# A change to a kernel

A Trainium2 kernel in raw Bass for eight cores. Each change is traced through the code before it is run; then its result is given, and at the end why.

## The inputs

From the reference program:

~~~python
D_MODEL = 1024
BATCH = 16
SEQ = 2048
DEPTH = 1
GLA_HEADS = 4
GLA_DK = D_MODEL // 2
GLA_DV = D_MODEL
GLA_HK = GLA_DK // GLA_HEADS
GLA_HV = GLA_DV // GLA_HEADS
GLA_RANK = 16
GLA_TAU = 16.0
GLA_CHUNK = 64
LOG_DECAY_FLOOR = -1.25
GMLP_WIDTH = D_MODEL
GMLP_GROUPS = 8
GMLP_GC = GMLP_WIDTH // GMLP_GROUPS
GMLP_CHUNK = 128
EPS = 1e-6
IN_SPLITS = (GLA_DK, GLA_DK, GLA_DV, GLA_DV, GLA_RANK, GLA_RANK,
             GMLP_WIDTH, GMLP_WIDTH, GMLP_WIDTH, D_MODEL, D_MODEL)
IN_WIDTH = sum(IN_SPLITS)
def setup_inputs(seed: int = 0) -> dict:
    key = jax.random.key(seed)
    ks = jax.random.split(key, 20)
    D = D_MODEL
    nrm = lambda k, shape, s: jax.random.normal(k, shape, dtype=jnp.float32) * s
    return {
        'x': nrm(ks[0], (BATCH, SEQ, D), 1.0),
        'c': nrm(ks[1], (BATCH, D), 1.0),
        'norm_g': 1.0 + nrm(ks[2], (DEPTH, D), 0.02),
        'w_ada': nrm(ks[3], (DEPTH, D, 3 * D), 0.5 * D ** -0.5),
        'b_ada': nrm(ks[4], (DEPTH, 3 * D), 0.02),
        'w_in': nrm(ks[5], (DEPTH, D, IN_WIDTH), D ** -0.5),
        'alpha_fw_w': nrm(ks[6], (DEPTH, GLA_RANK, GLA_DK), GLA_RANK ** -0.5),
        'alpha_fw_b': nrm(ks[7], (DEPTH, GLA_DK), 0.1),
        'alpha_bw_w': nrm(ks[8], (DEPTH, GLA_RANK, GLA_DK), GLA_RANK ** -0.5),
        'alpha_bw_b': nrm(ks[9], (DEPTH, GLA_DK), 0.1),
        'gla_norm_g': 1.0 + nrm(ks[10], (DEPTH, GLA_HEADS, GLA_HV), 0.02),
        'gmlp_ln_g': 1.0 + nrm(ks[11], (DEPTH, GMLP_WIDTH), 0.02),
        'gmlp_ln_b': nrm(ks[12], (DEPTH, GMLP_WIDTH), 0.02),
        'gmlp_ws': nrm(ks[13], (DEPTH, GMLP_GROUPS, GMLP_CHUNK, GMLP_CHUNK), GMLP_CHUNK ** -0.5),
        'gmlp_bs': 1.0 + nrm(ks[14], (DEPTH, GMLP_GROUPS, GMLP_CHUNK), 0.02),
        'w_br_gla': nrm(ks[15], (DEPTH, GLA_DV, D), GLA_DV ** -0.5),
        'w_br_gmlp': nrm(ks[16], (DEPTH, GMLP_WIDTH, D), GMLP_WIDTH ** -0.5),
        'w_out': nrm(ks[17], (DEPTH, D, D), D ** -0.5),
        'final_g': 1.0 + nrm(ks[18], (D,), 0.02),
    }
~~~

## The kernel

This version passes the check below. Parts that the changes do not touch are left out, as marked.

~~~python
from contextlib import ExitStack
import math
import numpy as np
import concourse.bass as bass
import concourse.mybir as mybir
from concourse.bass_utils import run_bass_kernel_spmd
F32 = mybir.dt.float32
BF16 = mybir.dt.bfloat16
I32 = mybir.dt.int32
AF = mybir.ActivationFunctionType
ALU = mybir.AluOpType
NCORES = 8
D = 1024
SEQ = 2048
NSEQ = 2
ST = 256
NST = NSEQ * SEQ // ST
PER = SEQ // ST
# ... lines 19 to 21 left out
C_Q, C_K, C_V, C_ZG, C_RAF, C_RAB, C_U, C_VS, C_ZM, C_MGLA, C_MGMLP = (
    0, 512, 1024, 2048, 3072, 3088, 3104, 4128, 5152, 6176, 7200)
H = (slice(0, 512), slice(512, 1024))
# ... lines 25 to 28 left out
def build_program():
    nc = bass.Bass("TRN2", target_bir_lowering=False)
    def din(name, shape, dt=F32):
        return nc.dram_tensor(name, list(shape), dt, kind="ExternalInput").ap()
# ... lines 33 to 44 left out
    w_brg = din("w_br_gla", [D, D])
    w_brm = din("w_br_gmlp", [D, D])
    w_out = din("w_out", [D, D])
# ... lines 48 to 53 left out
    out = nc.dram_tensor("out", [NSEQ * SEQ, D], F32, kind="ExternalOutput").ap()
    hts = nc.dram_tensor("s_hts", [NST, 128, 8 * ST], BF16, kind="Internal").ap()
    vsc = nc.dram_tensor("s_v", [NST, 128, 2 * D], BF16, kind="Internal").ap()
# ... lines 57 to 63 stand in the diff
    with ExitStack() as top:
        def sem(name):
            return top.enter_context(nc.semaphore(name))
        def sems(prefix, names):
            return [sem(prefix + n) for n in names.split()]
        def sb(stack, name, shape, dtype, n=None):
            if n is None:
                return stack.enter_context(nc.sbuf_tensor(name, list(shape), dtype))
            return [stack.enter_context(nc.sbuf_tensor("%s_%d" % (name, i), list(shape), dtype)) for i in range(n)]
        def flat(t):
            return t[:].rearrange("p a b -> p (a b)")
        P = [top.enter_context(nc.psum_tensor("ps%d" % i, [128, 1024], F32)) for i in range(4)]
        PB = [p[:, :].bitcast(BF16) for p in P]
        class Own:
            def __init__(self, s):
                self.sem, self.n = s, 0
            def mark(self, ins):
                ins.then_inc(self.sem, 1)
                self.n += 1
        own_a, own_d, own_p = Own(sem("act_own")), Own(sem("dve_own")), Own(sem("pool_own"))
        Wvs, Wu, Wv, Wzm, Wqk, Wst = [sb(top, "W%d" % i, [128, 8, 1024], BF16) for i in range(6)]
# ... lines 85 to 87 left out
        gngT = sb(top, "gngT", [128, 8], F32)
# ... lines 89 to 91 left out
        BB = sb(top, "BB", [128, 8, 128], F32)
        lngT = sb(top, "lngT", [128, 8], F32)
        G1T = sb(top, "G1T", [128, 8, NSEQ], F32)
# ... lines 95 to 101 stand in the diff
                                                  "wa_mm m_row m_t m_tr b_rs b_in b_wsb b_bb m_alpha m_msk")
        wa_ld = [sem("wa_ld%d" % i) for i in range(4)]
        x_ld = [sem("x_ld%d" % i) for i in range(2)]
        def st1(q):
            return q // PER, (q // PER) * PER + PER - 1 - q % PER
        def xrows(g, k):
            return x[g * ST + k * 128:g * ST + (k + 1) * 128, :]
        xn = sb(top, "xn", [128, 2, D], BF16)
        ss = sb(top, "ss", [128, 2], F32, 2)
        hT = sb(top, "hT", [128, 8, ST], BF16, 2)
        RA4 = sb(top, "RA4", [98, ST], BF16)
        L = [sb(top, "L" + dn, [128, 16, 65], F32) for dn in "fb"]
        C = [sb(top, "C" + dn, [128, 16, 65], F32) for dn in "fb"]
# ... lines 115 to 118 left out
        T = sb(top, "T", [128, D], F32)
        Sb = sb(top, "Sb", [128, D], BF16, 2)
        G = sb(top, "G", [128, D], F32, 2)
        st = sb(top, "st", [128, 2, 12], F32)
        mv = sb(top, "mv", [128, 2, 2], F32)
        vsn = sb(top, "vsn", [128, 2, D], BF16)
        gu = sb(top, "gu", [128, 2, D], F32)
        prodT = sb(top, "prodT", [128, 2, D], BF16)
# ... lines 127 to 133 stand in the diff
        lnbT = sb(top, "lnbT", [128, 8], F32)
        lorow = sb(top, "lorow", [98, 1], F32)
        i2 = sb(top, "i2", [2, 2], F32)
        wa = [flat(w).bitcast(F32)[:, k * 2 * D:(k + 1) * 2 * D] for w in (Wst, Wqk) for k in range(2)]
        mod = flat(gu)[0:2, :]
        bada2 = flat(qk).bitcast(F32)[0:2, :]
        A4 = [flat(prodT).bitcast(F32)[0:98, dn * 512:(dn + 1) * 512] for dn in range(2)]
        ws32 = T[:].rearrange("p (a b) -> p a b", a=8)
        msk32 = flat(ktok).bitcast(F32)
        ones32 = Sb[0][:].bitcast(F32)[:, 0:128]
        (p_ra, p_vs, p_kt, p_zf, p_zb, p_kv, p_u, p_v, p_zm, p_h, p_sg, p_q, p_k, p_gt) = sems(
            "p_", "ra vs kt zf zb kv u v zm h sg q k gt")
        (a_ss, a_vs, a_kt, a_ex, a_ln, a_s, a_u, a_lr, a_E, a_eg, a_zm, a_v) = sems(
# ... lines 147 to 172 stand in the diff
        sz = [flat(BB), flat(C[1])[:, 0:D]]
        og = [flat(wsT), mask65[:, 0:D]]
# ... lines 175 to 188 stand in the diff
        def q_of(g):
            return g // PER * PER + PER - 1 - g % PER
        def load_h(e, s):
# ... lines 192 to 198 left out
            e.dma_start(out=flat(hT[s % 2]), in_=hts[s]).then_inc(ld_h[s % 2], 16)
        def load_pr(e, s):
            e.wait_ge(st_pr, 16 * (q_of(s) + 1))
# ... lines 202 to 205 left out
            e.dma_start(out=flat(prodT2[s % 2]), in_=prs[s]).then_inc(ld_pr[s % 2], 16)
        def load_qk(e, s):
            e.wait_ge(st_qk, 16 * (q_of(s) + 1))
# ... lines 209 to 215 stand in the diff
            e.wait_ge(st_v[q % 2], 16 * (q // 2 + 1))
            if s >= 1:
                e.wait_ge(r_o, 2 * s)
# ... lines 219 to 222 left out
            e.dma_start(out=flat(vb2), in_=vsc[s]).then_inc(ld_v, 16)
        def load_sb(e, s):
# ... lines 225 to 228 left out
            for k in range(2):
                if (2 * s + k) % (2 * PER) != 2 * PER - 1:
# ... lines 231 to 233 left out
        def sp_setup(e):
            e.dma_start(out=scT[:], in_=cT[:, :, :]).then_inc(ld_sc, 16)
            for kc in range(8):
                if kc >= 4:
                    e.wait_ge(wa_mm, kc - 3)
# ... lines 239 to 245 stand in the diff
                    for dn in range(2):
                        e.dma_start(out=A4[dn], in_=A4_d[dn][:, :]).then_inc(ld_a4, 16)
                    e.dma_start(out=lorow[:], in_=lo_d[:, :]).then_inc(ld_a4, 16)
            e.dma_start(out=ws32, in_=wsT_d[:, :, :]).then_inc(b_in, 16)
            e.dma_start(out=flat(BB), in_=bs_d[0:1, :].broadcast_to([128, D])).then_inc(b_in, 16)
            e.dma_start(out=lnbT[:], in_=lnbT_d[:, :]).then_inc(b_in, 16)
            e.dma_start(out=lngT[:], in_=lngT_d[:, :]).then_inc(b_in, 16)
            e.dma_start(out=gngT[:], in_=gngT_d[:, :]).then_inc(b_in, 16)
            e.dma_start(out=msk32, in_=mskb_d[:, :]).then_inc(m_msk, 16)
        def sp_phase1(e):
# ... lines 256 to 262 stand in the diff
                e.dma_start(out=sbs[2 * st1(q)[1] + 1 - k], in_=Sb[(n - 1) % 2][:]).then_inc(st_sb[(n - 1) % 2], 16)
            def gate_load(kc):
                e.dma_start(out=stage[:, kc % 3, :], in_=w_ada[kc * 128:(kc + 1) * 128, 2 * D:3 * D]
                            ).then_inc(ld_ga[kc % 3], 16)
# ... lines 267 to 272 stand in the diff
            x_load(1)
            ht_store(0)
            for s in range(NST + 1):
                q = s - 1
                if q >= 0:
                    g = st1(q)[1]
                    if q % PER:
                        sb_store(q, 0)
                    e.wait_ge(d_kf, q + 1)
                    e.dma_start(out=qks[g], in_=flat(qk)).then_inc(st_qk, 16)
                if s + 2 < NST:
                    e.wait_ge(d_xn, s + 2)
                    x_load(s + 2)
                if s == NST - 1:
# ... lines 287 to 292 stand in the diff
                    e.wait_ge(p_u, 2 * NST)
                    w_load(Wu, W_MM, W_MM)
                if s == GATE_S - 1:
                    for kc in range(3):
                        gate_load(kc)
                    e.dma_start(out=grow, in_=b_ada[0:1, 2 * D:3 * D].broadcast_to([2, D])).then_inc(ld_bg, 16)
                if s == GATE_S:
                    for kc in range(3, 8):
                        e.wait_ge(p_gt, kc - 2)
                        gate_load(kc)
                    e.wait_ge(d_gt, 1)
# ... lines 304 to 313 stand in the diff
                    w_load(Wzm, W_BG, W_BG)
                    load_v(e, 0)
                    load_sb(e, 0)
                if s < NST:
                    g = st1(s)[1]
                    e.wait_ge(a_v, 2 * s + 2)
                    e.dma_start(out=vsc[g], in_=flat(vb[s % 2])).then_inc(st_v[s % 2], 16)
                if s == NST - 1:
                    e.wait_ge(p_v, 2 * NST)
                    w_load(Wv, W_BM, W_BM)
                if s < NST:
# ... lines 325 to 337 stand in the diff
                    if s + 1 < NST:
                        load_h(e, s + 1)
                        load_pr(e, s + 1)
                    for k in range(2):
# ... lines 342 to 362 stand in the diff
        def pool_setup(e):
            e.dma_start(out=ident[:], in_=ident_d[:, :]).then_inc(ld_id, 16)
            e.dma_start(out=mask65[:], in_=scan_d[0:1, :].broadcast_to([128, 1040])).then_inc(ld_id, 16)
            for blk in range(3):
                e.dma_start(out=Wra[:, :, 32 * blk:32 * blk + 32],
                            in_=w_in_v[:, :, C_RAF:C_RAF + 32]).then_inc(ld_wra, 16)
            e.memset(RA4[96:98, :], -1.0).then_inc(g_init, 1)
            e.wait_ge(g_init, 1)
            for dn in range(2):
                e.memset(flat(L[dn]), 0.0).then_inc(g_init, 1)
            e.memset(ones32, 1.0).then_inc(g_init, 1)
            e.memset(zero[:], 0.0).then_inc(g_init, 1)
            e.wait_ge(wa_ld[2], 32)
            for w, c0, s in ((Wvs, C_VS, ld_wvs), (Wu, C_U, ld_wu), (Wv, C_V, ld_wv), (Wzm, C_ZM, ld_wzm),
# ... lines 377 to 420 stand in the diff
                e.wait_ge(wa_ld[kc % 4], 16 * (kc // 4 + 1))
                for n in range(4):
                    ins = e.matmul(P[n // 2][0:2, H[n % 2]], lhsT=scT[:, kc, :], rhs=wa[kc % 4][:, n * 512:(n + 1) * 512],
                                   start=(kc == 0), stop=(kc == 7), skip_group_check=True)
                ins.then_inc(wa_mm, 1)
        def pe_mod(e):
            e.wait_ge(ld_c, 48)
            e.wait_ge(m_row, 2)
# ... lines 429 to 431 left out
            ins.then_inc(m_t, 1)
        def pe_rowsum(e):
            e.wait_ge(b_in, 80)
            e.wait_ge(g_init, 4)
            e.wait_ge(m_tr, 2)
# ... lines 437 to 439 left out
            ins.then_inc(b_rs, 1)
# ... lines 441 to 453 left out
        def pe_phase1(e):
# ... lines 455 to 489 left out
            for s in range(NST):
# ... lines 491 to 557 left out
                if s < NST:
# ... lines 559 to 561 left out
                    if s == 0:
                        e.wait_ge(b_wsb, 1)
                    sg(d, 0)
                    if s == 0:
                        e.wait_ge(ld_wqk, 16)
                    e.wait_ge(a_zm, 2 * s + 1)
                    fm(b, Wqk, h, 0).then_inc(p_q, 1)
                    if q >= 0 and has_kv(q, 1):
                        e.wait_ge(d_T, n_kv(q))
                    else:
                        e.wait_ge(a_v, 2 * s + 1)
# ... lines 573 to 578 stand in the diff
            def tm(pr, W, h, k):
                for n in range(2):
                    for kc in range(8):
                        ins = e.matmul(P[pr][:, H[n]], lhsT=h[:, kc, k * 128:(k + 1) * 128], rhs=W[:, kc, H[n]],
                                       start=(kc == 0), stop=(kc == 7))
                return ins
            def fm(pr, W, h, c0):
                for m in range(4):
                    for kc in range(8):
                        ins = e.matmul(P[pr][:, m * ST:(m + 1) * ST],
                                       lhsT=W[:, kc, c0 + m * 128:c0 + (m + 1) * 128], rhs=h[:, kc, :],
# ... lines 590 to 625 left out
            for s in range(NST + 1):
# ... lines 627 to 643 left out
                elif s < NST:
                    e.wait_ge(ld_qk, 16 * (s + 1))
                    e.wait_ge(v_bg, 2 * j + 1)
                    attn(a, 0)
                    e.wait_ge(v_bg, 2 * j + 2)
                    attn(c, 1)
                    e.wait_ge(v_bm, 2 * j + 1)
                    trans_kf()
                    e.wait_ge(ld_h[s % 2], 16 * (s // 2 + 1))
                    e.wait_ge(v_bm, 2 * j + 2)
                    tm(b, Wst, h, 0).then_inc(r_zg, 1)
                if s < NST:
# ... lines 656 to 658 left out
                    e.wait_ge(v_cp, 2 * s + 1)
                    e.wait_ge(ld_sb, 16 * (2 * (s + 1) - (s + 1) // PER))
                    gla_out(s, 0)
# ... lines 662 to 669 stand in the diff
                        e.wait_ge(v_bg, 2 * j + 2)
                    e.wait_ge(v_mrg, 2 * j + 2)
                    tm(c, Wqk, mrgT, 0).then_inc(r_wo, 1)
                if s < NST:
                    if has_kv(s, 1):
                        e.wait_ge(v_T, n_state(s, 0) + 1)
                        kv(s, 1)
                    e.wait_ge(v_cp, 2 * s + 2)
                    e.wait_ge(b_zg, 2 * s + 1)
                    gla_out(s, 1)
                if j >= 0:
                    if s < NST:
                        e.wait_ge(v_T, n_kv(s))
                    else:
                        e.wait_ge(v_bm, 2 * j + 1)
                    tm(d, Wqk, mrgT, 1).then_inc(r_wo, 1)
                if s < NST:
                    if j >= 0:
                        e.wait_ge(v_wo, 2 * j + 1)
                    tm(c, Wst, h, 1).then_inc(r_zg, 1)
                    if s == 0:
                        e.wait_ge(ld_w2[W_ML], 16)
                    e.wait_ge(v_og, 2 * s + 1)
# ... lines 693 to 715 left out
                    e.wait_ge(b_mm, 2 * s + 1)
                    fm(c, Wzm, ogT, 512).then_inc(r_bg, 1)
                    if s == 0:
                        e.wait_ge(ld_w2[W_BM], 16)
                    e.wait_ge(ld_pr[s % 2], 16 * (s // 2 + 1))
                    e.wait_ge(b_mm, 2 * s + 2)
                    fm(d, Wv, prodT2[s % 2], 0).then_inc(r_bm, 1)
                    fm(b, Wv, prodT2[s % 2], 512).then_inc(r_bm, 1)
        def act_setup(e):
            e.wait_ge(ld_sc, 16)
            e.activation(out=scT[:], in_=scT[:], func=AF.Silu).then_inc(sc_rdy, 1)
        def act_phase1(e):
            def state(q, k):
# ... lines 729 to 732 left out
                e.activation(out=Sb[(n - 1) % 2][:], in_=T[:], func=AF.Copy).then_inc(a_s, 1)
            def sumsq(q):
                if q >= 1:
# ... lines 736 to 742 stand in the diff
                e.wait_ge(own_a.sem, own_a.n)
                e.activation(out=ss[q % 2][:], in_=ss[q % 2][:], func=AF.Exp, scale=-0.5).then_inc(a_ss, 1)
            def gelu_vs(s, k):
                e.wait_ge(p_vs, 2 * s + k + 1)
                if s >= 1:
                    e.wait_ge(d_sg, 2 * (s - 1) + k + 1)
                e.activation(out=G[k][:], in_=P[b][:, :], func=AF.Gelu).then_inc(a_vs, 1)
            def gelu_u(s, n):
                e.wait_ge(p_u, 2 * s + n + 1)
                if s >= 1:
                    e.wait_ge(d_sg, 2 * (s - 1) + n + 1)
                e.activation(out=gu[:, n, :], in_=P[(d, a)[n]][:, :], func=AF.Gelu).then_inc(a_u, 1)
# ... lines 755 to 760 left out
            def decays(s, dn):
                lo, sg_ = dir_off[dn]
                e.wait_ge(d_sc, 2 * s + dn + 1)
                src = C[dn][:, :, lo:lo + 64]
# ... lines 765 to 771 left out
            for s in range(NST + 1):
# ... lines 773 to 806 left out
                if s < NST:
# ... lines 808 to 812 left out
                    own_a.mark(e.activation(out=mv[:, :, 1], in_=mv[:, :, 1], func=AF.Ln, bias=EPS))
                    e.wait_ge(own_a.sem, own_a.n)
                    e.activation(out=mv[:, :, 1], in_=mv[:, :, 1], func=AF.Exp, scale=-0.5).then_inc(a_lr, 1)
                    decays(s, 0)
                    decays(s, 1)
                    g = st1(s)[1]
                    e.activation(out=egf[:, g, :], in_=tot[0][:], func=AF.Exp)
                    e.activation(out=egb[:, g, :], in_=tot[1][:], func=AF.Exp).then_inc(a_eg, 1)
                    for n in range(2):
# ... lines 822 to 827 stand in the diff
                e.wait_ge(r_at, 2 * s + k + 1)
                if s >= 1:
# ... lines 830 to 833 left out
            def silu_zg(s, k):
                e.wait_ge(r_zg, 2 * s + k + 1)
                if s >= 1:
                    e.wait_ge(v_og, 2 * (s - 1) + k + 1)
                else:
                    e.wait_ge(d_sg, 2 * NST)
                    e.wait_ge(d_kb, NST)
                e.activation(out=sz[k][:], in_=P[(b, c)[k]][:, :], func=AF.Silu).then_inc(b_zg, 1)
            def state(s, k):
                n = n_state(s, k)
                e.wait_ge(v_Ts, n)
                if 2 * s + k >= 2:
                    e.wait_ge(r_o, 2 * s + k - 1)
                else:
                    e.wait_ge(st_sb[0], 16 * (PER * 2 - 1))
                    e.wait_ge(st_sb[1], 16 * (PER * 2 - 1))
# ... lines 850 to 852 left out
            def sumsq_o(s, k):
# ... lines 854 to 859 left out
                for h4 in range(4):
                    own_a.mark(e.activation(out=og[k][:, h4 * 256:(h4 + 1) * 256],
                                            in_=P[(a, b)[k]][:, h4 * 256:(h4 + 1) * 256], func=AF.Square,
                                            accum_out=sso[:, 4 * k + h4:4 * k + h4 + 1]))
            for s in range(NST + 1):
                j = s - 1
                if s < NST:
# ... lines 867 to 873 left out
                    e.activation(out=flat(ktok), in_=PB[d][:, 0:1024], func=AF.Copy).then_inc(b_kt, 1)
# ... lines 875 to 878 left out
                    e.wait_ge(own_a.sem, own_a.n)
                    own_a.mark(e.activation(out=sso[:], in_=sso[:], func=AF.Ln, scale=1.0 / 256, bias=EPS))
                    e.wait_ge(own_a.sem, own_a.n)
                    e.activation(out=sso[:], in_=sso[:], func=AF.Exp, scale=-0.5).then_inc(b_ro, 1)
                    if s + 1 < NST and (s + 1) % PER:
                        state(s + 1, 0)
                    silu_zg(s, 1)
# ... lines 886 to 896 stand in the diff
                        e.wait_ge(r_ml, 2 * s + n + 1)
                        if s >= 1:
                            e.wait_ge(v_mrg, 2 * (s - 1) + n + 1)
# ... lines 900 to 902 left out
                        e.activation(out=tl[n][:], in_=P[(a, d)[n]][:, :], func=AF.Tanh, scale=0.5).then_inc(b_ml, 1)
# ... lines 904 to 908 left out
                    e.activation(out=flat(ogT), in_=PB[b][:, :], func=AF.Copy).then_inc(b_ot, 1)
                    for n in range(2):
# ... lines 911 to 916 stand in the diff
                    own_a.mark(e.activation(out=ssx[:], in_=ssx[:], func=AF.Ln, scale=1.0 / D, bias=EPS))
                    e.wait_ge(own_a.sem, own_a.n)
                    e.activation(out=ssx[:], in_=ssx[:], func=AF.Exp, scale=-0.5).then_inc(b_rx, 1)
        def dve_setup(e):
            e.wait_ge(ld_a4, 48)
            for dn in range(2):
                own_d.mark(e.tensor_copy(out=alpha4[dn][0:98, :], in_=A4[dn]))
            e.wait_ge(own_d.sem, own_d.n)
            for dn in range(2):
                e.tensor_tensor(out=alpha4[dn][64:96, :], in0=A4[dn][64:96, :], in1=alpha4[dn][64:96, :],
                                op=ALU.subtract).then_inc(m_alpha, 1)
                e.scalar_tensor_tensor(out=alpha4[dn][96:98, :], in0=alpha4[dn][96:98, :],
                                       scalar=lorow[96:98, 0:1], in1=A4[dn][96:98, :], op0=ALU.mult,
                                       op1=ALU.subtract).then_inc(m_alpha, 1)
        def dve_mod(e):
            e.wait_ge(ld_c, 48)
            e.wait_ge(wa_mm, 8)
            for n in range(2):
                e.tensor_tensor(out=mod[:, n * 1024:(n + 1) * 1024], in0=P[n][0:2, :],
                                in1=bada2[:, n * 1024:(n + 1) * 1024], op=ALU.add).then_inc(m_row, 1)
            e.wait_ge(m_t, 1)
# ... lines 938 to 951 left out
        def dve_phase1(e):
# ... lines 953 to 969 left out
            def mults(s, kinds, pr):
                for kind, dn, ex, sm in kinds:
                    ins = e.tensor_tensor(out=qk[:, kind, :].rearrange("p (m t) -> p m t", t=64),
# ... lines 973 to 975 left out
            def decay(s, dn):
# ... lines 977 to 982 left out
                e.wait_ge(own_d.sem, own_d.n)
# ... lines 984 to 986 left out
                e.wait_ge(own_d.sem, own_d.n)
                lo = dir_off[dn][0]
                first = C[dn][:].rearrange("p (m two) t -> p m two t", two=2)[:, :, 0, lo:lo + 64]
                e.tensor_tensor(out=first, in0=first,
                                in1=tot[dn][:].rearrange("p (m two) -> p m two", two=2)[:, :, 0:1].broadcast_to(
                                    [128, 8, 64]), op=ALU.subtract).then_inc(d_sc, 1)
            def stats(s, k):
# ... lines 994 to 996 left out
                for n in range(2):
                    own_d.mark(e.bn_stats(out=st[:, k, 6 * n:6 * n + 6], in_=G[k][:, H[n]]))
                e.wait_ge(own_d.sem, own_d.n)
                e.bn_aggr(out=mv[:, k, :], in_=st[:, k, :]).then_inc(d_bn, 1)
            def norm_x(q):
                e.wait_ge(a_ss, q + 1)
# ... lines 1003 to 1009 stand in the diff
                seq = st1(q)[0]
                e.wait_ge(p_h, q + 1)
# ... lines 1012 to 1014 left out
                for kc in range(8):
                    ins = e.tensor_scalar(out=hT[q % 2][:, kc, :], in0=PB[d][:, kc * ST:(kc + 1) * ST],
                                          scalar1=G1T[:, kc, seq:seq + 1], scalar2=SHT[:, kc, seq:seq + 1],
                                          op0=ALU.mult, op1=ALU.add)
                ins.then_inc(d_h, 1)
            def gu_zm(s, n):
                e.wait_ge(a_zm, 2 * s + n + 1)
                e.wait_ge(a_u, 2 * s + n + 1)
                e.tensor_tensor(out=gu[:, n, :], in0=gu[:, n, :], in1=G[n][:], op=ALU.mult).then_inc(d_gz, 1)
            def gating(s, n):
                e.wait_ge(p_sg, 2 * s + n + 1)
                e.wait_ge(d_gz, 2 * s + n + 1)
                for g4 in range(4):
                    m = 4 * n + g4
                    gv = G[n][:, g4 * ST:(g4 + 1) * ST].rearrange("p (k t) -> p k t", t=128)
                    ins = e.scalar_tensor_tensor(
# ... lines 1031 to 1102 left out
        def dve_phase2(e):
            def copy_b(s, k):
                e.wait_ge(b_A, 2 * s + k + 1)
                e.copy_predicated(out=A[k][:], mask=mskb[:], data=P[(a, c)[k]][:, 512:1024]).then_inc(v_cp, 1)
            def scale_T(s, k):
# ... lines 1108 to 1113 left out
                ins.then_inc(v_Ts, 1)
            def add_T(s, k):
# ... lines 1116 to 1120 left out
                if s % PER == 0 and k == 0:
                    e.tensor_copy(out=T[:], in_=P[d][:, :]).then_inc(v_T, 1)
                else:
                    e.tensor_tensor(out=T[:], in0=P[d][:, :], in1=T[:], op=ALU.add).then_inc(v_T, 1)
                e.wait_ge(v_T, n_state(s, k) + 1)
            def residual(j, k):
# ... lines 1127 to 1133 stand in the diff
                if s >= 1:
                    e.wait_ge(r_ot, s)
                for h4 in range(4):
                    hc = slice(h4 * 256, (h4 + 1) * 256)
                    ins = e.scalar_tensor_tensor(out=og[k][:, hc], in0=P[(a, b)[k]][:, hc],
                                                 scalar=sso[:, 4 * k + h4:4 * k + h4 + 1], in1=sz[k][:, hc],
                                                 op0=ALU.mult, op1=ALU.mult)
                ins.then_inc(v_og, 1)
            def merge(s, n):
                e.wait_ge(r_bm, 2 * s + n + 1)
                e.wait_ge(b_mm, 2 * s + n + 1)
                e.scalar_tensor_tensor(out=tmm[n][:], in0=tmm[n][:], scalar=1.0, in1=P[(d, b)[n]][:, :],
                                       op0=ALU.add, op1=ALU.mult).then_inc(v_bm, 1)
                e.wait_ge(v_bm, 2 * s + n + 1)
                if s >= 1:
                    e.wait_ge(r_wo, 2 * s)
                else:
                    e.wait_ge(st_v[1], 16 * NST // 2)
# ... lines 1152 to 1158 stand in the diff
                    copy_b(s, 0)
                    copy_b(s, 1)
                    add_T(s, 0)
# ... lines 1162 to 1168 left out
                if s < NST:
                    gate_o(s, 0)
                    gate_o(s, 1)
                    for n in range(2):
                        e.wait_ge(r_bg, 2 * s + n + 1)
                        e.wait_ge(b_ml, 2 * s + n + 1)
                        e.scalar_tensor_tensor(out=tl[n][:], in0=tl[n][:], scalar=1.0, in1=P[(a, c)[n]][:, :],
# ... lines 1176 to 1184 stand in the diff
                    merge(s, 1)
        with nc.Block("all") as block:
            @block.sync
            def _(e):
# ... lines 1189 to 1192 left out
            def _(e):
# ... lines 1194 to 1196 left out
            def _(e):
# ... lines 1198 to 1201 left out
            def _(e):
# ... lines 1203 to 1206 left out
            def _(e):
# ... lines 1208 to 1220 left out
def make_in_maps(inp):
# ... lines 1222 to 1229 left out
    shared = dict(
# ... lines 1231 to 1243 left out
        w_out=f(inp["w_out"]).reshape(D, D),
# ... lines 1245 to 1263 left out
~~~

## The check

Each version is built for the chip and then run in the instruction-level simulator with its race detector on. The run must end, and the outputs must be finite and agree with the reference within bounds. A version can fail by a data race, a semaphore race, a deadlock, NaN or inf, wrong values, a read of memory that it has not written, or a refusal by the build. The simulator fills memory that was never written with NaN and refuses most reads of bytes that still belong to an earlier tile.

## Change 1, to the kernel above

~~~diff
--- before.py
+++ after.py
@@ -57,7 +57,7 @@
     qks = nc.dram_tensor("s_qk", [NST, 128, 4 * D], BF16, kind="Internal").ap()
     prs = nc.dram_tensor("s_pr", [NST, 128, 8 * ST], BF16, kind="Internal").ap()
     sbs = nc.dram_tensor("s_sb", [2 * NST, 128, D], BF16, kind="Internal").ap()
-    wst = nc.dram_tensor("s_wst", [7, 128, 8 * D], BF16, kind="Internal").ap()
+    wst = nc.dram_tensor("s_wst", [6, 128, 8 * D], BF16, kind="Internal").ap()
     gates = nc.dram_tensor("s_gate", [2, D], F32, kind="Internal").ap()
     W_ZG, W_ML, W_MM, W_BM, W_BG, W_O = range(6)
     w_in_v = w_in.rearrange("(kc p) n -> p kc n", p=128)
@@ -95,7 +95,8 @@
         SHT = sb(top, "SHT", [128, 8, NSEQ], F32)
         mask65 = sb(top, "mask65", [128, 1040], BF16)
         egb = sb(top, "egb", [128, NST, 16], F32)
-        xt = sb(top, "xt", [128, D], F32, 2)
+        xts = sb(top, "xt", [128, 2, D], F32)
+        xt = [xts[:, k, :] for k in range(2)]
         scT = sb(top, "scT", [128, 8, NSEQ], F32)
         (ld_c, ld_a4, ld_id, ld_wra, ld_wvs, ld_wu, ld_wv, ld_wzm, ld_wqk, ld_sc, sc_rdy, wa_mm, m_row, m_t, m_tr, b_rs,
          b_in, b_wsb, b_bb, m_alpha, m_msk) = sems("", "ld_c ld_a4 ld_id ld_wra ld_wvs ld_wu ld_wv ld_wzm ld_wqk ld_sc sc_rdy "
@@ -127,7 +128,7 @@
         zero = sb(top, "zero", [128, 1], F32)
         warm = sb(top, "warm", [128, NST], F32)
         stage = flat(Wst).bitcast(F32).rearrange("p (k n) -> p k n", n=D)
-        grow, gateB = stage[0:2, 3, :], stage[:, 0, :]
+        grow = stage[0:2, 3, :]
         fin = [stage[:, 1, :], stage[:, 2, :]]
         fout = [flat(Wst)[:, 6 * D:7 * D], flat(Wst)[:, 7 * D:8 * D]]
         ngT = sb(top, "ngT", [128, 8], F32)
@@ -147,26 +148,24 @@
             "a_", "ss vs kt ex ln s u lr E eg zm v")
         (d_ra, d_kb, d_kf, d_q, d_bn, d_xn, d_T, d_Ts, d_sc, d_vsn, d_h, d_sp, d_sg, d_gz, d_gt) = sems(
             "d_", "ra kb kf q bn xn T Ts sc vsn h sp sg gz gt")
-        g_init, g_fold = sems("g_", "init fold")
+        g_init, a_fold = sems("", "g_init a_fold")
         st_qk, st_pr, st_gt, ld_bg, ld_gB, st_w = sems("", "st_qk st_pr st_gt ld_bg ld_gB st_w")
         st_sb, st_hT, st_v, ld_ga = [[sem("%s%d" % (n, i)) for i in range(k)] for n, k in
                                      (("st_sb", 2), ("st_hT", 2), ("st_v", 2), ("ld_ga", 3))]
         ld_f, st_f = [[sem("%s%d" % (n, i)) for i in range(2)] for n in ("ld_f", "st_f")]
         ld_w2 = sems("ld_w2", "zg ml mm bm bg wo")
         GATE_S = 2
-        folds = ([(w_brg, kc, W_BG) for kc in range(8)] + [(w_out, kc, W_O) for kc in range(8)]
-                 + [(w_out, kc, W_O + 1) for kc in range(8)])
-        FOLD_S, FOLD_N = 4, 3
+        FOLD_S = 4
         dir_off = ((1, 1), (0, -1))
         def n_kv(q):
             return 15 * (q // PER) + min(2 * (q % PER) + 2, 15)
         def has_kv(q, k):
             return k == 0 or q % PER != PER - 1
-        qk2 = flat(gu).bitcast(BF16).rearrange("p (k n) -> p k n", k=4)
+        qk2 = flat(xts).bitcast(BF16).rearrange("p (k n) -> p k n", k=4)
         vb2 = vb[0]
         SbL = vsn
         prodT2 = [flat(L[i]).bitcast(BF16)[:, 0:2 * D].rearrange("p (k t) -> p k t", t=ST) for i in range(2)]
-        xt2 = [xt[0], xt[1], G[0], G[1]]
+        xt2 = [G[0][:], G[1][:], gu[:, 0, :], gu[:, 1, :]]
         fg = flat(xn).bitcast(F32)
         Sf = Sb
         A = alpha4
@@ -175,14 +174,14 @@
         ogT = flat(C[0]).bitcast(BF16)[:, 0:2 * D].rearrange("p (k t) -> p k t", t=ST)
         tl = [flat(qk).bitcast(F32)[:, i * D:(i + 1) * D] for i in range(2)]
         mrgT = flat(vb[1]).rearrange("p (k t) -> p k t", t=ST)
-        junk = prodT
+        gateB = flat(prodT).bitcast(F32)
         tmm = sb(top, "tmm", [128, D], F32, 2)
         sso = sb(top, "sso", [128, 8], F32)
         ssx = sb(top, "ssx", [128, 2], F32)
         (r_at, r_kt, r_zg, r_kv, r_o, r_wo, r_ml, r_ot, r_mm, r_bg, r_bm) = sems(
             "r_", "at kt zg kv o wo ml ot mm bg bm")
         (b_A, b_kt, b_zg, b_s, b_ro, b_x, b_ml, b_ot, b_mm, b_rx) = sems("b_", "A kt zg s ro x ml ot mm rx")
-        (v_cp, v_T, v_Ts, v_wo, v_og, v_bg, v_bm, v_mrg, v_fin) = sems("v_", "cp T Ts wo og bg bm mrg fin")
+        (v_cp, v_T, v_Ts, v_wo, v_xr, v_og, v_bg, v_bm, v_mrg, v_fin) = sems("v_", "cp T Ts wo xr og bg bm mrg fin")
         ld_fg, ld_qk, ld_v, ld_sb = sems("", "ld_fg ld_qk ld_v ld_sb")
         ld_h, ld_pr, ld_x, st_o = [[sem("%s%d" % (n, i)) for i in range(k)] for n, k in
                                    (("ld_h", 2), ("ld_pr", 2), ("ld_x", 4), ("st_o", 4))]
@@ -209,7 +208,7 @@
             if s >= 1:
                 e.wait_ge(r_o, 2 * s)
             else:
-                e.wait_ge(d_sg, 2 * NST)
+                e.wait_ge(d_xn, NST)
             e.dma_start(out=flat(qk2), in_=qks[s]).then_inc(ld_qk, 16)
         def load_v(e, s):
             q = q_of(s)
@@ -239,7 +238,7 @@
                 e.dma_start(out=wa[kc % 4], in_=w_ada[kc * 128:(kc + 1) * 128, 0:2 * D]).then_inc(wa_ld[kc % 4], 16)
                 if kc == 3:
                     for k in range(2):
-                        e.dma_start(out=xt[k][:], in_=xrows(st1(0)[1], k)).then_inc(x_ld[k], 16)
+                        e.dma_start(out=xt[k], in_=xrows(st1(0)[1], k)).then_inc(x_ld[k], 16)
                     e.dma_start(out=bada2, in_=b_ada[0:1, 0:2 * D].broadcast_to([2, 2 * D])).then_inc(ld_c, 16)
                     e.dma_start(out=ngT[:], in_=ngT_d[:, :]).then_inc(ld_c, 16)
                     e.dma_start(out=i2[:], in_=i2_d[:, :]).then_inc(ld_c, 16)
@@ -256,7 +255,7 @@
             def x_load(q):
                 g = st1(q)[1]
                 for k in range(2):
-                    e.dma_start(out=xt[k][:], in_=xrows(g, k)).then_inc(x_ld[k], 16)
+                    e.dma_start(out=xt[k], in_=xrows(g, k)).then_inc(x_ld[k], 16)
             def sb_store(q, k):
                 n = n_state(q, k)
                 e.wait_ge(a_s, n)
@@ -267,6 +266,13 @@
             def ht_store(q):
                 e.wait_ge(d_h, q + 1)
                 e.dma_start(out=hts[st1(q)[1]], in_=flat(hT[q % 2])).then_inc(st_hT[q % 2], 16)
+            def fold_load(kc):
+                if kc >= 2:
+                    e.wait_ge(a_fold, kc - 1)
+                e.dma_start(out=fin[kc % 2], in_=w_brg[kc * 128:(kc + 1) * 128, :]).then_inc(ld_f[kc % 2], 16)
+            def fold_store(kc):
+                e.wait_ge(a_fold, kc + 1)
+                e.dma_start(out=wst[W_BG][:, kc * D:(kc + 1) * D], in_=fout[kc % 2]).then_inc(st_f[kc % 2], 16)
             def w_load(slot, k, w):
                 e.dma_start(out=flat(slot), in_=wst[w]).then_inc(ld_w2[k], 16)
             e.wait_ge(d_xn, 1)
@@ -287,6 +293,7 @@
                     e.wait_ge(p_vs, 2 * NST)
                     w_load(Wvs, W_ML, W_ML)
                     load_h(e, 0)
+                    load_qk(e, 0)
                 if q >= 0:
                     sb_store(q, 1)
                 if s == NST - 1:
@@ -304,10 +311,18 @@
                     e.dma_start(out=gates[:, :], in_=grow).then_inc(st_gt, 16)
                 if s + 1 < NST:
                     ht_store(s + 1)
+                if FOLD_S <= s < FOLD_S + 8:
+                    fold_store(s - FOLD_S)
+                if s == GATE_S + 1:
+                    e.wait_ge(st_gt, 16)
+                    fold_load(0)
+                    fold_load(1)
+                if FOLD_S <= s < FOLD_S + 6:
+                    fold_load(s - FOLD_S + 2)
                 if s == NST - 2:
-                    e.wait_ge(st_w, 64)
+                    e.wait_ge(st_w, 80)
                     for k in range(2):
-                        e.wait_ge(st_f[k], 16 * len(folds) // 2)
+                        e.wait_ge(st_f[k], 64)
                     w_load(Wst, W_ZG, W_ZG)
                 if s == NST - 1:
                     e.wait_ge(p_zm, 2 * NST)
@@ -325,13 +340,14 @@
                     e.wait_ge(d_sg, 2 * s + 2)
                     e.dma_start(out=prs[g], in_=flat(prodT)).then_inc(st_pr, 16)
                 if s == NST - 1:
-                    load_qk(e, 0)
                     e.wait_ge(p_k, NST)
                     w_load(Wqk, W_O, W_O)
         def sp_phase2(e):
             load_pr(e, 0)
             e.wait_ge(p_h, NST)
             e.dma_start(out=fg[:], in_=fin_g[0:1, :].broadcast_to([128, D])).then_inc(ld_fg, 16)
+            e.wait_ge(st_pr, 16 * NST)
+            e.dma_start(out=gateB, in_=gates[0:1, :].broadcast_to([128, D])).then_inc(ld_gB, 16)
             for s in range(NST + 1):
                 j = s - 1
                 if s < NST:
@@ -342,21 +358,21 @@
                         r = (2 * s + k) % 4
                         if s >= 2:
                             e.wait_ge(st_o[r], 16 * (s // 2))
-                        elif s == 1:
+                        elif s == 0:
                             e.wait_ge(d_sg, 2 * NST)
-                        e.dma_start(out=xt2[r][:], in_=xrows(s, k)).then_inc(ld_x[r], 16)
+                        e.dma_start(out=xt2[r], in_=xrows(s, k)).then_inc(ld_x[r], 16)
                     if s + 1 < NST:
                         load_qk(e, s + 1)
                         load_v(e, s + 1)
                         load_sb(e, s + 1)
                 if s == PER:
-                    e.wait_ge(r_wo, 2 * PER)
-                    e.dma_start(out=flat(Wqk), in_=wst[W_O + 1]).then_inc(ld_w2[W_O], 16)
+                    e.wait_ge(v_wo, 2 * PER)
+                    e.dma_start(out=gateB, in_=gates[1:2, :].broadcast_to([128, D])).then_inc(ld_gB, 16)
                 if j >= 0:
                     for k in range(2):
                         e.wait_ge(v_fin, 2 * j + k + 1)
                         r = (2 * j + k) % 4
-                        e.dma_start(out=out[j * ST + k * 128:j * ST + (k + 1) * 128, :], in_=xt2[r][:]
+                        e.dma_start(out=out[j * ST + k * 128:j * ST + (k + 1) * 128, :], in_=xt2[r]
                                     ).then_inc(st_o[r], 16)
             for r in range(4):
                 e.wait_ge(st_o[r], 16 * NST // 2)
@@ -377,44 +393,19 @@
                              (Wqk, C_Q, ld_wqk)):
                 if w is Wqk:
                     e.wait_ge(wa_mm, 8)
-                e.dma_start(out=w[:], in_=w_in_v[:, :, c0:c0 + 1024]).then_inc(s, 16)
+                    for n in range(2):
+                        e.dma_start(out=w[:, :, H[n]], in_=w_in_v[:, :, c0 + n * 512:c0 + (n + 1) * 512]).then_inc(s, 16)
+                else:
+                    e.dma_start(out=w[:], in_=w_in_v[:, :, c0:c0 + 1024]).then_inc(s, 16)
         def pool_phase1(e):
-            def fold_load(k):
-                src, kc, _ = folds[k]
-                e.dma_start(out=fin[k % 2], in_=src[kc * 128:(kc + 1) * 128, :]).then_inc(ld_f[k % 2], 16)
-            def fold(k):
-                src, kc, dst = folds[k]
-                e.wait_ge(ld_f[k % 2], 16 * (k // 2 + 1))
-                if k >= 2:
-                    e.wait_ge(st_f[k % 2], 16 * (k // 2))
-                if dst == W_BG:
-                    by = gngT[:, kc:kc + 1].broadcast_to([128, D])
-                else:
-                    e.wait_ge(ld_gB, 16 * (dst - W_O + 1))
-                    by = gateB
-                e.tensor_tensor(out=fout[k % 2], in0=fin[k % 2], in1=by, op=ALU.mult).then_inc(g_fold, 1)
-                e.wait_ge(g_fold, k + 1)
-                e.dma_start(out=wst[dst][:, kc * D:(kc + 1) * D], in_=fout[k % 2]).then_inc(st_f[k % 2], 16)
-                if k + 2 < len(folds):
-                    fold_load(k + 2)
-            for s in range(NST):
+            for s in range(1, 6):
+                w, src = ((W_ML, w_in_v[:, :, C_MGLA:C_MGLA + 1024]),
+                          (W_MM, w_in_v[:, :, C_MGMLP:C_MGMLP + 1024]),
+                          (W_BM, w_brm.rearrange("(kc p) n -> p kc n", p=128)),
+                          (W_ZG, w_in_v[:, :, C_ZG:C_ZG + 1024]),
+                          (W_O, w_out.rearrange("(kc p) n -> p kc n", p=128)))[s - 1]
                 e.wait_ge(p_u, 2 * s + 1)
-                if 1 <= s < 5:
-                    w, src = ((W_ML, w_in_v[:, :, C_MGLA:C_MGLA + 1024]),
-                              (W_MM, w_in_v[:, :, C_MGMLP:C_MGMLP + 1024]),
-                              (W_BM, w_brm.rearrange("(kc p) n -> p kc n", p=128)),
-                              (W_ZG, w_in_v[:, :, C_ZG:C_ZG + 1024]))[s - 1]
-                    e.dma_start(out=wst[w].rearrange("p (a b) -> p a b", a=8), in_=src).then_inc(st_w, 16)
-                if s == FOLD_S - 1:
-                    e.wait_ge(st_gt, 16)
-                    fold_load(0)
-                    fold_load(1)
-                    e.dma_start(out=gateB, in_=gates[0:1, :].broadcast_to([128, D])).then_inc(ld_gB, 16)
-                if s >= FOLD_S:
-                    for k in range(FOLD_N * (s - FOLD_S), min(FOLD_N * (s - FOLD_S + 1), len(folds))):
-                        fold(k)
-                        if k == 15:
-                            e.dma_start(out=gateB, in_=gates[1:2, :].broadcast_to([128, D])).then_inc(ld_gB, 16)
+                e.dma_start(out=wst[w].rearrange("p (a b) -> p a b", a=8), in_=src).then_inc(st_w, 16)
         def pe_setup(e):
             e.wait_ge(sc_rdy, 1)
             for kc in range(8):
@@ -573,6 +564,8 @@
                     sg(c, 1)
                     e.wait_ge(a_zm, 2 * s + 2)
                     tm(a, Wv, h, 1).then_inc(p_v, 1)
+                    if s == 0:
+                        e.wait_ge(ld_wqk, 32)
                     e.wait_ge(d_sp, 2 * s + 1)
                     fm(d, Wqk, h, 512).then_inc(p_k, 1)
         def pe_phase2(e):
@@ -662,8 +655,6 @@
                 if j >= 0:
                     if j == 0:
                         e.wait_ge(ld_w2[W_O], 16)
-                    if j == PER:
-                        e.wait_ge(ld_w2[W_O], 32)
                     if s < NST:
                         e.wait_ge(v_cp, 2 * s + 2)
                     else:
@@ -736,7 +727,7 @@
                     e.wait_ge(p_h, q)
                 for k in range(2):
                     e.wait_ge(x_ld[k], 16 * (q + 1))
-                    own_a.mark(e.activation(out=xn[:, k, :], in_=xt[k][:], func=AF.Square, accum_out=ss[q % 2][:, k:k + 1]))
+                    own_a.mark(e.activation(out=xn[:, k, :], in_=xt[k], func=AF.Square, accum_out=ss[q % 2][:, k:k + 1]))
             def rstd(q):
                 e.wait_ge(own_a.sem, own_a.n)
                 own_a.mark(e.activation(out=ss[q % 2][:], in_=ss[q % 2][:], func=AF.Ln, scale=1.0 / D, bias=EPS))
@@ -822,6 +813,13 @@
                         e.wait_ge(p_zm, 2 * s + n + 1)
                         e.wait_ge(d_vsn, 2 * s + n + 1)
                         e.activation(out=G[n][:], in_=P[(b, a)[n]][:, :], func=AF.Silu).then_inc(a_zm, 1)
+                    if FOLD_S <= s < FOLD_S + 8:
+                        kc = s - FOLD_S
+                        e.wait_ge(ld_f[kc % 2], 16 * (kc // 2 + 1))
+                        if kc >= 2:
+                            e.wait_ge(st_f[kc % 2], 16 * (kc // 2))
+                        e.activation(out=fout[kc % 2], in_=fin[kc % 2], func=AF.Identity, scale=gngT[:, kc:kc + 1]
+                                     ).then_inc(a_fold, 1)
                     v_evac(s, 1)
         def act_phase2(e):
             def a_copy(s, k):
@@ -886,11 +884,9 @@
                 if j >= 0:
                     if j >= 1:
                         e.wait_ge(v_fin, 2 * j)
-                    else:
-                        e.wait_ge(st_pr, 16 * NST)
                     for k in range(2):
-                        e.wait_ge(v_wo, 2 * j + k + 1)
-                        own_a.mark(e.activation(out=junk[:, k, :], in_=xt2[(2 * j + k) % 4][:], func=AF.Square,
+                        e.wait_ge(v_xr, 2 * j + k + 1)
+                        own_a.mark(e.activation(out=tmm[k][:].bitcast(BF16)[:, 0:D], in_=xt2[(2 * j + k) % 4], func=AF.Square,
                                                 accum_out=ssx[:, k:k + 1]))
                 if s < NST:
                     for n in range(2):
@@ -911,6 +907,7 @@
                         e.wait_ge(r_mm, 2 * s + n + 1)
                         if s >= 1:
                             e.wait_ge(v_mrg, 2 * (s - 1) + n + 1)
+                        e.wait_ge(own_a.sem, own_a.n)
                         e.activation(out=tmm[n][:], in_=P[(c, d)[n]][:, :], func=AF.Tanh, scale=0.5).then_inc(b_mm, 1)
                 if j >= 0:
                     e.wait_ge(own_a.sem, own_a.n)
@@ -1003,7 +1000,7 @@
                 if q >= 1:
                     e.wait_ge(p_h, q)
                 for k in range(2):
-                    ins = e.tensor_scalar(out=xn[:, k, :], in0=xt[k][:], scalar1=ss[q % 2][:, k:k + 1], scalar2=None,
+                    ins = e.tensor_scalar(out=xn[:, k, :], in0=xt[k], scalar1=ss[q % 2][:, k:k + 1], scalar2=None,
                                           op0=ALU.mult)
                 ins.then_inc(d_xn, 1)
             def h_evac(q):
@@ -1127,7 +1124,13 @@
                 r = (2 * j + k) % 4
                 e.wait_ge(r_wo, 2 * j + k + 1)
                 e.wait_ge(ld_x[r], 16 * (j // 2 + 1))
-                e.tensor_tensor(out=xt2[r][:], in0=P[(c, d)[k]][:, :], in1=xt2[r][:], op=ALU.add).then_inc(v_wo, 1)
+                e.wait_ge(ld_gB, 16 * (j // PER + 1))
+                e.wait_ge(v_mrg, 2 * j + k + 1)
+                if k == 0 and j >= 1:
+                    e.wait_ge(b_mm, 2 * j + 2)
+                e.tensor_tensor(out=tmm[k][:], in0=P[(c, d)[k]][:, :], in1=gateB, op=ALU.mult).then_inc(v_wo, 1)
+                e.wait_ge(v_wo, 2 * j + k + 1)
+                e.tensor_tensor(out=xt2[r], in0=tmm[k][:], in1=xt2[r], op=ALU.add).then_inc(v_xr, 1)
             def gate_o(s, k):
                 e.wait_ge(b_ro, s + 1)
                 e.wait_ge(b_zg, 2 * s + k + 1)
@@ -1152,7 +1155,6 @@
                     e.wait_ge(p_kv, n_kv(NST - 1))
                 e.tensor_tensor(out=flat(mrgT)[:, n * 1024:(n + 1) * 1024], in0=tmm[n][:], in1=tl[n][:], op=ALU.add
                                 ).then_inc(v_mrg, 1)
-            e.wait_ge(ld_fg, 16)
             for s in range(NST + 1):
                 j = s - 1
                 if s < NST:
@@ -1176,9 +1178,11 @@
                                                op0=ALU.add, op1=ALU.mult).then_inc(v_bg, 1)
                 if j >= 0:
                     e.wait_ge(b_rx, j + 1)
+                    if j == 0:
+                        e.wait_ge(ld_fg, 16)
                     for k in range(2):
                         r = (2 * j + k) % 4
-                        e.scalar_tensor_tensor(out=xt2[r][:], in0=xt2[r][:], scalar=ssx[:, k:k + 1], in1=fg[:],
+                        e.scalar_tensor_tensor(out=xt2[r], in0=xt2[r], scalar=ssx[:, k:k + 1], in1=fg[:],
                                                op0=ALU.mult, op1=ALU.mult).then_inc(v_fin, 1)
                 if s < NST:
                     merge(s, 0)
~~~

### Trace

1. The diff, in order.
- `wst` shrinks from 7 to 6 slots.
- `xt` becomes views of one `xts` [128,2,D].
- `gateB` moves from `stage[:,0,:]` to `flat(prodT)`. `junk` goes.
- `g_fold` gives way to `a_fold`, and the Pool fold list goes. `qk2` moves from `gu` to `xts`. `xt2` becomes G[0], G[1], gu halves. `v_xr` is added.
- `load_qk(0)` waits `d_xn` and is issued earlier.
- SP gains `fold_load`, `fold_store`; `st_w` becomes 80, `st_f` 64.
- Phase 2 loads `gateB` twice on `ld_gB`, and the second `Wqk` load goes.
- Pool splits the `Wqk` load in two on `ld_wqk`, and its phase 1 becomes five DRAM copies.
- PE waits `ld_wqk` 32 before the k half, and drops the wait on `ld_w2[W_O]` 32.
- ACT does the fold; Square writes into `tmm`; tanh waits for `own_a`.
- DVE `residual` multiplies by `gateB` and then adds; `ld_fg` is waited at j == 0.

2. `wst` slots: `W_ZG` to `W_O` are 0 to 5 and six entries suffice; the only user of `W_O + 1` was removed with its wait. Pool s=1..5 writes ML, MM, BM, ZG and O with 16 each, total 80. SP waits for 80 at s=14, before every `w_load`. Since 80 is the full total, it does not matter which copy ends first.

3. Fold handshake. At s=3 SP waits `st_gt` 16, after `d_gt`, so the gate buffers and `grow` are finished. It then loads fin[0] and fin[1] on separate semaphores. ACT at s=4 (kc=0) waits `ld_f[0]` 16, writes fout[0] and increments `a_fold` to 1; SP at s=4 stores it.
- `fold_load(2)` waits `a_fold` 1, so fin[0] has been read.
- At s=6, kc=2 waits `ld_f[0]` 32 and `st_f[0]` 16, and store 0 was issued at s=4.
- Last: kc=7 at s=11 waits `ld_f[1]` 64 and `st_f[1]` 48. Four stores per parity give the 64 waited at s=14.

Could SP block in `fold_store` while ACT needs a later SP command? ACT's fold at s precedes `v_evac(s, 1)`; the loads it needs were issued two trips earlier, and x tile s+2 was issued earlier in the same trip. No cycle is visible. `gngT` arrives under `b_in`; PE waits for its full 80 in `pe_rowsum`, and ACT follows PE through `p_` waits. The per-partition scale pointer on an ACTIVATE is legal.

4. `qk2` in `xts`. The size is 2*1024 fp32 = 4096 bf16, as required. At s=15 `load_qk(e, 0)` waits `st_qk` 16*8 and `d_xn` 16. The last x load is tile 15, issued at s=13; `norm_x(15)` is its last reader, after ACT's sum of squares through `a_ss`. SP passed `d_h` 16 at s=14, so no hang follows. Later loads wait `r_o`.

5. `xt2` in G and gu. SP waits `d_sg` 32 at s=0, before loading G, and at s=1 it loads gu on the same in-order issuer. Gating is the last phase-1 use of both. `qk2` no longer lies in gu. Reuse at s=2 waits `st_o[r]` 16. Closed.

6. `gateB` in prodT: the load waits `st_pr` 16*16, all stores of prodT, and `st_gt` was waited on the same queue. prodT holds 2048 bf16 = 1024 fp32 per partition. The second load at s=8 waits `v_wo` 16, meaning all multiplies for j=0..7. `residual(8)` waits `ld_gB` 32. Could `v_wo` 16 hang SP? `residual(7)` needs tile 8's loads, issued at s=7, so it can run. Closed.

7. `tmm` reuse. `residual(j,k)` waits `v_mrg` 2j+k+1, so `merge(j,k)` has finished reading. It writes tmm[k], waits `v_wo`, adds into xt2 and increments `v_xr`. ACT's Square waits `v_xr` and overwrites the first half of tmm[k]. The later tanh waits `own_a`, which counts those Squares, then writes. For j=0, k=1: `v_mrg` 2 and `v_xr` 2. Order is complete. The wait on `b_mm` 2j+2 was already met by `merge(j, 1)`. PE waits `v_wo`, now the PSUM read itself, which is the right point to free the bank. The final scaling follows `b_rx`, hence Square, hence `v_xr`.

8. The split weight load. Pool runs, with w as Wqk:
`for n in range(2): e.dma_start(out=w[:, :, H[n]], ...).then_inc(s, 16)`, where s is `ld_wqk`.
The preceding `e.wait_ge(wa_mm, 8)` comes once per trip of the outer loop, before both DMAs. No wait stands between the n=0 and n=1 commands, so both can be in flight with one semaphore, running 0 to 32.

PE at s=0 does `e.wait_ge(ld_wqk, 16)` and then `fm(b, Wqk, h, 0)`, which reads `W[:, kc, 0:512]`, exactly the columns that the n=0 DMA writes. Before the change a single DMA raised `ld_wqk` by 16, so 16 was the full count. It is now half of the total.

Question: can 16 be reached without the first half landed? The Trainium skill, on DMA, states that a DMA's 16 increments come from engines that finish independently, that DMAs on one engine are not ordered by their queue, and that with two in flight on one semaphore a wait for the first multiple of 16 can pass early because the later one's completions fill the count. For example, 12 increments from n=0 and 4 from n=1 make 16 while part of columns 0 to 511 is still missing.

Does another wait on PE cover n=0? `ld_wqk` 32 stands later in the same trip, before `fm(d, Wqk, h, 512)`, too late for the q matmul. The `a_zm` wait concerns activations. Nothing printed between the loads and the first `fm` waits for the q half alone. Pool's later phase-1 commands wait only on `p_u`.

So the second wait (32, full total) is sound and the first is not. The increments that can meet the wait on 16 come from two different DMAs.

9. Does another partial wait share this shape? `x_ld` and `ld_x` have one semaphore per slot, `ld_f` one per parity; `ld_gB` has its second load ordered after the first's consumers; `ld_c` 48, `b_in` 80 and `st_w` 80 are totals. Only `ld_wqk` at 16 is ambiguous.

10. Weighing. The fold, buffer moves, `gateB` and residual chains close, and the arithmetic is consistent: the gate multiplies the output rows instead of w_out's columns, with row 0 for tiles 0 to 7 and row 1 afterwards. The outstanding fault is in phase 1 at s=0: a wait on 16 that either of two unordered DMAs can help meet. The ambiguity holds on every schedule, even if the timing happens to land the q half first. The forecast is a report of a semaphore race on `ld_wqk`; the accompanying unordered read of `Wqk` would be a data race from the same cause.

Verdict before the run: it fails with a semaphore race (chance of passing: 9 in 100).

### Result

The version failed with a semaphore race.

~~~text
SemaphoreRace: PE (I-1138) waits for semaphore $111 ld_wqk >= 16, which can be met by Pool (I-807) (incremented it to 16) and also by Pool (I-808) (incremented it to 32): on hardware the wait may pass after either.
~~~

## Trying a fix

Step 8 found this fault. The message's PE I-1138 is the wait for 16 before the q matmul; Pool I-807 and I-808 are the n=0 and n=1 loads, both raising `ld_wqk` ($111). Each half needs its own semaphore; the totals listed in step 9 need no change.

~~~diff
--- before.py
+++ after.py
@@ -149,5 +149,5 @@
         (d_ra, d_kb, d_kf, d_q, d_bn, d_xn, d_T, d_Ts, d_sc, d_vsn, d_h, d_sp, d_sg, d_gz, d_gt) = sems(
             "d_", "ra kb kf q bn xn T Ts sc vsn h sp sg gz gt")
-        g_init, a_fold = sems("", "g_init a_fold")
+        g_init, a_fold, ld_wk = sems("", "g_init a_fold ld_wk")
         st_qk, st_pr, st_gt, ld_bg, ld_gB, st_w = sems("", "st_qk st_pr st_gt ld_bg ld_gB st_w")
         st_sb, st_hT, st_v, ld_ga = [[sem("%s%d" % (n, i)) for i in range(k)] for n, k in
@@ -395,5 +395,6 @@
                     e.wait_ge(wa_mm, 8)
                     for n in range(2):
-                        e.dma_start(out=w[:, :, H[n]], in_=w_in_v[:, :, c0 + n * 512:c0 + (n + 1) * 512]).then_inc(s, 16)
+                        e.dma_start(out=w[:, :, H[n]], in_=w_in_v[:, :, c0 + n * 512:c0 + (n + 1) * 512]
+                                    ).then_inc((s, ld_wk)[n], 16)
                 else:
                     e.dma_start(out=w[:], in_=w_in_v[:, :, c0:c0 + 1024]).then_inc(s, 16)
@@ -566,5 +567,5 @@
                     tm(a, Wv, h, 1).then_inc(p_v, 1)
                     if s == 0:
-                        e.wait_ge(ld_wqk, 32)
+                        e.wait_ge(ld_wk, 16)
                     e.wait_ge(d_sp, 2 * s + 1)
                     fm(d, Wqk, h, 512).then_inc(p_k, 1)
~~~

Only the n=0 load now raises `ld_wqk`, so 16 is its full count before the q matmul. The n=1 load raises `ld_wk`, and 16 there covers columns 512 to 1023 before the k matmul. The patch adds one semaphore. A left-out wait for 32 on `ld_wqk` would hang, but none is expected. The main doubt is a second fault in the fold or buffer moves that the first report hid; the printed handshakes close. Chance of passing: 87 in 100.

The patched version passed the check.

The run confirms that the report is gone and the version passes, but the patched version was not run on a chip. The patch cures the fault: each half of `Wqk` has its own semaphore, and each wait for 16 is for one DMA's full count. It adds no order between the halves and gives up no part of the change. The forecast's "none is expected" is a guess at left-out lines; no hang followed.

## Why change 1 failed

A wait for a count names one transfer only if no other unordered increment can help to reach it. The Trainium skill's DMA page gives the reason: two DMAs in flight on one semaphore can together fill the first 16 before the first transfer has landed. Before the change, one DMA filled all of `Wqk`, so 16 was its full count.

A chip is exposed as well: PE could read q columns not yet written. The same DMA page reports stale reads from this pattern in one test program; this kernel on a chip is not run.

The trace in hindsight. The forecast before the first run was right. Step 8 decided it and holds: it found the pair of DMAs, the two totals, and that the later wait comes too late for the q matmul.

The printed code contradicts three details, none of which bears on the verdict. Step 8 says that the wait on `wa_mm` comes once per trip of the outer loop; it stands under `if w is Wqk:` and so comes in that trip alone. Step 3 says that ACT's fold loads were issued two trips earlier; for kc=0 the load is issued at s=3 and used at s=4, one trip later. Step 2 speaks of the only user of `W_O + 1`; both the fold list that wrote that slot and the SP load that read it were removed.

Step 8's example of 12 and 4 increments is an illustration, not run. Its statement that nothing else covers the q half rests on printed lines, since parts of PE's phase 1 are left out; the message bears it out. Step 3's "follows PE through `p_` waits" rests partly on ACT lines left out.

The failing run settled the doubt on `ld_wqk` alone. The patched version keeps the fold, buffer and gate changes as the diff has them and passes, so the check found no second fault behind the first. Its pass tests them together and none of their waits singly.

To carry over. When one DMA is split into several on the same semaphore, recheck every wait on it: a wait for less than the new total, with the DMAs unordered among themselves, names no particular transfer. Give each part that is needed early its own semaphore, order the later DMAs after that wait, or wait for the full total.
